# A change to a kernel

A Trainium2 kernel in Tile for eight cores. Each change is traced through the code before it is run; then its result is given, and at the end why.

## The inputs

From the reference program:

~~~python
D_MODEL = 1024
BATCH = 1
SEQ = 512
DEPTH = 2
HEAD_DIM = 64
ROPE_DIMS = HEAD_DIM // 4
ROPE_THETA = 500000.0
Q_BLOCK = 128
CONV_W = 3
CONV_WIDTH = 512
DIFF_HEADS = 4
DIFF_V_DIM = 2 * HEAD_DIM
NSA_HEADS = 8
NSA_GROUPS = 2
NSA_HPG = NSA_HEADS // NSA_GROUPS
CMP_BLOCK = 32
CMP_STRIDE = 16
SEL_BLOCK = 64
SEL_TOPK = 16
N_LOCAL_SEL = 2
WINDOW = 512
PHI_HIDDEN = 128
BRANCH_WIDTH = 512
N_BRANCHES = 3
D_FF = 2816
ALPHA = (2 * DEPTH) ** 0.25
BETA = (8 * DEPTH) ** -0.25
LN_EPS = 1e-5
NEG = -1e30
BIG = 1e30
COL_SIZES = (CONV_WIDTH, CONV_WIDTH, CONV_WIDTH,
             DIFF_HEADS * 2 * HEAD_DIM, DIFF_HEADS * 2 * HEAD_DIM, DIFF_HEADS * DIFF_V_DIM,
             NSA_HEADS * HEAD_DIM, 6 * NSA_GROUPS * HEAD_DIM, N_BRANCHES * NSA_HEADS,
             N_BRANCHES * D_MODEL)
D_IN = sum(COL_SIZES)
SPLIT_POINTS = tuple(int(c) for c in np.cumsum(COL_SIZES)[:-1])
kernel_name = 'hybrid_conv_diffattn_nsa_trunk'
_drawn_inputs = setup_float32
def setup_float32(seed: int = 0) -> dict:
    key = jax.random.key(0)
    k = jax.random.split(key, 20)
    def nrm(kk, shape, scale):
        return jax.random.normal(kk, shape, jnp.float32) * scale
    return {
        'x': nrm(k[0], (BATCH, SEQ, D_MODEL), 1.0),
        'w_in': nrm(k[1], (DEPTH, D_MODEL, D_IN), D_MODEL ** -0.5),
        'conv_a_w': nrm(k[2], (DEPTH, CONV_W, CONV_WIDTH), CONV_W ** -0.5),
        'diff_lambda': nrm(k[3], (DEPTH, 4, HEAD_DIM), 0.1),
        'diff_subln': 1.0 + nrm(k[4], (DEPTH, DIFF_V_DIM), 0.02),
        'nsa_cmp_pos': nrm(k[5], (DEPTH, 2, CMP_BLOCK, HEAD_DIM), 0.1),
        'nsa_phi_w1': nrm(k[6], (DEPTH, 2, CMP_BLOCK * HEAD_DIM, PHI_HIDDEN), (CMP_BLOCK * HEAD_DIM) ** -0.5),
        'nsa_phi_w2': nrm(k[7], (DEPTH, 2, PHI_HIDDEN, HEAD_DIM), PHI_HIDDEN ** -0.5),
        'w_branch': nrm(k[8], (DEPTH, N_BRANCHES, BRANCH_WIDTH, D_MODEL), BRANCH_WIDTH ** -0.5),
        'w_o': nrm(k[9], (DEPTH, D_MODEL, D_MODEL), BETA * D_MODEL ** -0.5),
        'ln1_g': 1.0 + nrm(k[10], (DEPTH, D_MODEL), 0.02),
        'ln1_b': nrm(k[11], (DEPTH, D_MODEL), 0.02),
        'ffn_w_up': nrm(k[12], (DEPTH, D_MODEL, 2 * D_FF), D_MODEL ** -0.5),
        'ffn_conv_w': nrm(k[13], (DEPTH, CONV_W, 2 * D_FF), CONV_W ** -0.5),
        'ffn_conv_b': nrm(k[14], (DEPTH, 2 * D_FF), 0.02),
        'ffn_w_down': nrm(k[15], (DEPTH, D_FF, D_MODEL), BETA * D_FF ** -0.5),
        'ln2_g': 1.0 + nrm(k[16], (DEPTH, D_MODEL), 0.02),
        'ln2_b': nrm(k[17], (DEPTH, D_MODEL), 0.02),
    }
def setup_float32(seed=0):
    import zlib
    import numpy as np
    out = dict(_drawn_inputs(seed))
    spreads = {}
    factors = {'diff_lambda': 6.817, 'diff_subln': 8.0, 'nsa_cmp_pos': 8.0, 'ffn_conv_b': 5.922}
    for name, (base, spread) in spreads.items():
        noise = np.random.default_rng([zlib.crc32(name.encode()), seed]).standard_normal(out[name].shape)
        drawn = base * np.exp(spread * noise) if base else spread * noise
        out[name] = __import__('jax').numpy.asarray(drawn.astype(out[name].dtype))
    for name, factor in factors.items():
        out[name] = (out[name] * factor).astype(out[name].dtype)
    return out
def setup_inputs():
    return {k: jnp.asarray(v).astype(jnp.bfloat16) for k, v in setup_float32(0).items()}
~~~

## The kernel

This version passes the check below. Parts that the changes do not touch are left out, as marked.

~~~python
import math
import ml_dtypes
import numpy as np
import concourse.bass as bass
from concourse import mybir
AF = mybir.ActivationFunctionType
ALU = mybir.AluOpType
AX = mybir.AxisListType
BF = mybir.dt.bfloat16
F32 = mybir.dt.float32
S = 512
D = 1024
DEPTH = 2
DFF = 2816
FC = DFF // 8
ALPHA = (2 * DEPTH) ** 0.25
EPS = 1e-5
NEGM = -1e30
NCMP = 31
ZC = 547
ALL8 = ("core_a", "core_b", "hbm")
DBG = None
def input_shard_spec():
    return {
        "conv_a_w": (None, None, ALL8),
        "w_branch": (None, None, None, ALL8),
        "w_o": (None, None, ALL8),
        "ffn_w_down": (None, ALL8, None),
    }
# ... lines 30 to 68 left out
def kernel(tc, ins, outs):
    nc = tc.nc
    out = outs[0]
    V, A, P, T = nc.vector, nc.scalar, nc.gpsimd, nc.tensor
# ... lines 73 to 84 left out
    NTB, NTP, NTF = tb.shape[1], tp.shape[2], tf.shape[1]
    def dbg(name, ap):
        if DBG is not None:
            DBG(nc, name, ap)
    from contextlib import ExitStack
    with ExitStack() as es:
# ... lines 91 to 96 left out
        def MM():
            return pmm.tile([128, 512], F32, tag="mm", name="mm")
        TT = MM
        cb = cpool.tile([128, NTB], BF, name="cb")
        xt = one.tile([128, 4, D], BF, tag="xt", name="xt")
# ... lines 102 to 105 left out
        cp = cpool.tile([128, NTP], BF, name="cp")
        cf = cpool.tile([128, NTF], F32, name="cf")
# ... lines 108 to 112 left out
        nhalf = cpool.tile([128, 2], F32, name="nhalf")
        V.memset(nhalf[:], -0.5)
        yR = [xpool.tile([128, 8, 384], BF, name=f"yR{h}") for h in range(2)]
        mdh = [xpool.tile([128, 4096], BF, name=f"mdh{h}") for h in range(2)]
# ... lines 117 to 119 left out
        gR = [[xpool.tile([128, 8, 256], BF, name=f"gR{n}{h}") for h in range(2)] for n in range(2)]
        sR = [[xpool.tile([128, 8, 4], F32, name=f"sR{n}{h}") for h in range(2)] for n in range(2)]
        cR = [xpool.tile([128, 8, 192], BF, name=f"cR{h}") for h in range(2)]
# ... lines 123 to 126 left out
        def seg(l, off, wd):
            return w_in[l][:, bass.ds(off, wd)].rearrange("(k p) c -> p k c", p=128)
        def loads(l, s, which, gated):
            def go(dst, src):
                if gated[0]:
                    z = dst
                    while len(z.shape) > 2:
                        z = z[:, 0]
                    V.memset(z[0:1, 0:1], 0.0)
                nc.sync.dma_start(out=dst, in_=src)
            if "wt" in which:
                s.wt = wpool.tile([128, 8, ZC], BF, tag="wt", name=f"wt{l}")
# ... lines 139 to 155 left out
            if "w1" in which:
                s.w1 = wpool.tile([128, 32, 128], BF, tag="w1", name=f"w1_{l}")
                s.w2 = wpool.tile([128, 2, 64], BF, tag="w2", name=f"w2_{l}")
# ... lines 159 to 165 left out
            if "wg" in which:
                s.wg = wpool.tile([128, 8, 384], BF, tag="wg", name=f"wg{l}")
# ... lines 168 to 170 left out
            if "br" in which:
                wac = wpool.tile([128, 8, 128], BF, tag="wac", name=f"wac{l}")
                wb = wpool.tile([128, 4, 128], BF, tag="wb", name=f"wb{l}")
                wo = wpool.tile([128, 8, 128], BF, tag="wo", name=f"wo{l}")
# ... lines 175 to 183 left out
            if "ffn" in which:
                wu = wpool.tile([128, 8, 768], BF, tag="wu", name=f"wu{l}")
                wd_ = wpool.tile([128, 3, D], BF, tag="wd", name=f"wd{l}")
# ... lines 187 to 204 left out
        L = [St() for _ in range(DEPTH)]
# ... lines 206 to 217 left out
        ones_f = cpool.tile([1, 128], F32, name="ones_f")
        V.memset(ones_f[:], 1.0)
        flg = cpool.tile([128, 3], F32, name="flg")
        cch = cpool.tile([128, 3, 4, 16], F32, name="cch")
        sch = cpool.tile([128, 3, 4, 16], F32, name="sch")
# ... lines 223 to 225 left out
        r1 = one.tile([1, 2 * 192], BF, name="r1")
        P.dma_start(out=r1[:], in_=ins["conv_a_w"].rearrange("l j c -> (l j c)").rearrange("(a f) -> a f", a=1))
        posr = one.tile([32, 2, 2, 64], BF, name="posr")
        P.dma_start(out=posr[:], in_=ins["nsa_cmp_pos"].rearrange("l v j d -> j l v d"))
        lr = one.tile([1, 2, 4, 64], BF, name="lr")
        P.dma_start(out=lr[:], in_=ins["diff_lambda"].rearrange("(a l) v d -> a l v d", a=1))
        rows = one.tile([128, 128], BF, name="rows")
# ... lines 233 to 237 left out
        rows2 = one.tile([8, 2, FC], BF, name="rows2")
# ... lines 239 to 245 left out
        gbo = [cpool.tile([2, 2, 128], BF, name=f"gbo{n}") for n in range(2)]
# ... lines 247 to 252 left out
        gbf = cpool.tile([2, D], BF, name="gbf")
# ... lines 254 to 264 left out
        prm = cpool.tile([128, 128], F32, name="prm")
        fpr = cpool.tile([128, 6, 8], F32, name="fpr")
        gbT = cpool.tile([128, 2, 2, 8, 2], BF, name="gbT")
        caw = cpool.tile([128, 2, 3, 64], BF, name="caw")
        nlam = cpool.tile([128, 2], F32, name="nlam")
        slg = cpool.tile([128, 2], F32, name="slg")
        posT = cpool.tile([128, 2, 32], BF, name="posT")
        diag = [cpool.tile([128, 6, 3, 128], BF, name=f"dg{l}") for l in range(2)]
        def own(ln, gb, l):
            i = 64 + 2 * (2 * ln + gb) + l
            return prm[:, i : i + 1]
        gh = cpool.tile([128, 2], F32, name="gh")
        def fconv(l, au, j, t):
            i = 3 * l + j if j < 3 else 6 + l
            return fpr[:, 3 * au + t, i : i + 1]
        nl = one.tile([1, 2], F32, name="nl")
        def params0():
            lp = one.tile([1, 2, 2, 64], F32, name="lp")
            lr4 = lr[:].rearrange("a l (v w) d -> a l v w d", w=2)
            V.tensor_tensor(lp[:], lr4[:, :, :, 0, :], lr4[:, :, :, 1, :], ALU.mult)
            ls = one.tile([1, 2, 2], F32, name="ls")
            V.tensor_reduce(ls[:], lp[:], AX.X, ALU.add)
            A.activation(ls[:], ls[:], AF.Exp)
            V.tensor_tensor(nl[:], ls[:, :, 1], ls[:, :, 0], ALU.subtract)
            for l in range(2):
                li = 0.8 - 0.6 * math.exp(-0.3 * l)
                V.tensor_scalar(nl[:, l : l + 1], nl[:, l : l + 1], -li, None, ALU.add)
        def params1():
            pt = TT()
            T.matmul(pt[:, 0:384], ones_b[0:1, :], r1[:], start=True, stop=True)
            T.matmul(pt[:, 384:386], ones_f[0:1, :], nl[:], start=True, stop=True)
            for l in range(2):
                T.matmul(pt[:, 400 + 32 * l : 432 + 32 * l], posr[:, l].rearrange("j v d -> j (v d)"), ident[0:32, 0:32], start=True, stop=True)
            V.tensor_copy(caw[:], pt[:, 0:384].rearrange("p (l j c) -> p l j c", l=2, j=3))
            V.tensor_copy(nlam[:], pt[:, 384:386])
            V.tensor_copy(posT[:], pt[:, 400:464].rearrange("p (l j) -> p l j", l=2))
# ... lines 301 to 322 left out
        def make_diag(l):
            for t in range(6):
                for j in range(3):
                    if j == 1:
                        V.tensor_scalar(diag[l][:, t, j, :], ident, fconv(l, t // 3, j, t % 3), None, ALU.mult)
                    else:
                        A.activation(diag[l][:, t, j, :], ident, AF.Copy, scale=fconv(l, t // 3, j, t % 3))
                yield
        pfq = [iter(())]
        def bcast(dst, src, pfn=4, a2a=False):
            sem = cc.sems[semi[0]]
            semi[0] += 1
            if a2a:
                cc.remote_dma_broadcast_einops(dst, src, remote_sem=sem, rearrange="R p S f -> S p R f")
            else:
                cc.remote_dma_broadcast_einops(dst, src, remote_sem=sem, repeat="R p f -> S p R f")
            cc.wait_inc(sem, 16, acquire=[dst])
            for _ in range(pfn):
                next(pfq[0], None)
        class Norm:
            def __init__(self, l, n, h, col=True):
                self.col = col
                st = work.tile([128, 2, 2], F32, tag="st", name="st")
                V.tensor_reduce(st[:].rearrange("p b s -> p (b s)"), sR[n][h][:].rearrange("p r s -> p s r"), AX.X, ALU.add)
                m2 = work.tile([128, 2], F32, tag="m2", name="m2")
                V.tensor_tensor(m2[:], st[:, :, 0], st[:, :, 0], ALU.mult)
                ve = work.tile([128, 2], F32, tag="ve", name="ve")
                V.scalar_tensor_tensor(ve[:], st[:, :, 1], EPS, m2[:], ALU.add, ALU.subtract)
                self.rstd = work.tile([128, 2], F32, tag="rstd", name="rstd", bufs=4)
                P.tensor_tensor(self.rstd[:], ve[:], nhalf[:, 0:2], ALU.pow)
                self.nsb = work.tile([128, 2, 3], BF, tag="nsb", name="nsb", bufs=4)
# ... lines 354 to 356 left out
            def fin(self):
# ... lines 358 to 367 left out
                self.rows = work.tile([2, 256], BF, tag="lnr", name="lnr", bufs=4)
                V.tensor_copy(self.rows[:], pt[0:2, 256:512])
                if self.col:
                    self.bc = work.tile([128, 256], F32, tag="lbc", name="lbc", bufs=4)
                    A.copy(self.bc[:], pt[:, 0:256])
        def gw(dst, w, ln, l, ncol):
# ... lines 374 to 376 left out
            gc = one.tile([128, 9, 2], BF, tag="gc", name="gc")
# ... lines 378 to 395 left out
        def resid_send(l, n, h, ps, scale):
            r = work.tile([128, 256], BF, tag="r", name="r")
            rg = work.tile([128, 256], BF, tag="rg", name="rg", bufs=4)
            sq = work.tile([128, 256], BF, tag="sq", name="sq")
# ... lines 400 to 409 left out
            def send():
                pt = TT()
                for b in range(2):
                    T.matmul(pt[:, 2 * b : 2 * b + 1], r[:, 128 * b : 128 * b + 128], ones_b[:, 0:1], start=True, stop=True)
                    T.matmul(pt[:, 2 * b + 1 : 2 * b + 2], sq[:, 128 * b : 128 * b + 128], ones_b[:, 0:1], start=True, stop=True)
                ss = work.tile([128, 4], F32, tag="ss4", name="ss4", bufs=4)
                V.tensor_scalar(ss[:], pt[:, 0:4], 1.0 / D, None, ALU.mult)
                bcast(sR[n][h][:], ss[:], (4 + 2 * h) if n else 6 * (1 - h))
            return rg, send
        evi = [0]
        def evac(dst, src, sc=None):
            evi[0] += 1
            if evi[0] % 2:
                if sc is None:
                    V.tensor_copy(dst, src)
                else:
                    V.tensor_scalar(dst, src, sc, None, ALU.mult)
            else:
                A.activation(dst, src, AF.Copy, scale=1.0 if sc is None else sc)
        def layer_tiles(l):
            s = L[l]
            s.vsw = one.tile([128, 4, 2, 65], BF, tag="vsw", name="vsw")
            s.vd = one.tile([128, 4, 129], BF, tag="vd", name="vd")
            s.zc = one.tile([128, 4, 195], BF, tag="zc", name="zc")
            P.memset(s.vsw[:, :, :, 64:65], 1.0)
            P.memset(s.vd[:, :, 128:129], 1.0)
            s.kdT = one.tile([128, 512], BF, tag="kdT", name="kdT")
            s.qdT = one.tile([128, 256], BF, tag="qdT", name="qdT")
            s.kswT = one.tile([128, 512], BF, tag="kswT", name="kswT")
            s.nqT = one.tile([128, 512], BF, tag="nqT", name="nqT")
            s.kcvT = one.tile([128, 512], BF, tag="kcvT", name="kcvT")
            s.yt = one.tile([128, 4, 128], BF, tag="yt", name="yt")
            s.up = one.tile([128, 4, 3, 64], BF, tag="up", name="up")
            s.ng = one.tile([128, 4, 3], F32, tag="ng", name="ng")
            s.tg = one.tile([128, 3, 512], BF, tag="tg", name="tg")
            s.oc = one.tile([128, 4, 64], F32, tag="oc", name="oc")
            s.hb = one.tile([128, 2], F32, tag="hb", name="hb")
            s.hg = one.tile([128, 2, NCMP], BF, tag="hg", name="hg")
            s.kcc = one.tile([64, NCMP], BF, tag="kcc", name="kcc")
            s.xa = work.tile([128, 512], BF, tag="xa", name="xa")
# ... lines 450 to 454 left out
        def ffn_tiles(l):
            s = L[l]
            s.hbuf = one.tile([128, 6, 514], BF, tag="xt", name="hbuf")
            P.memset(s.hbuf[:, :, 0:2], 0.0)
            s.xb = work.tile([128, 512], BF, tag="xa", name="xb")
            s.gbu = one.tile([2, 768], BF, tag="gbu", name="gbu")
            return gw(s.gbu, s.ffn[0], 0, l, 768)
        def fold_in(l):
            s = L[l]
            s.gbz = one.tile([2, ZC], BF, name="gbz")
            s.gbg = one.tile([2, 384], BF, name="gbg")
            yield from gw(s.gbz, s.wt, 1, l - 1, ZC)
            yield from gw(s.gbg, s.wg, 1, l - 1, 384)
        def ropes():
            for i in range(3):
                cb4, sb4 = (t[:, i].rearrange("p (h u) d -> p h u d", h=2) for t in (cch, sch))
                V.tensor_scalar(cb4, c6[:, :, 0:2], -1.0, flg[:, i : i + 1], ALU.add, ALU.mult)
                V.tensor_scalar(sb4, s6[:, :, 0:2], flg[:, i : i + 1], None, ALU.mult)
            V.tensor_scalar(cch[:], cch[:], 1.0, None, ALU.add)
        def Z(l, h):
# ... lines 475 to 477 left out
            zs = work.tile([128, 960], BF, tag="zs", name="zs")
# ... lines 479 to 481 left out
            def mm(pt, b, c0=0, c1=352, k0=0, k1=8):
                for k in range(k0, k1):
                    T.matmul(
                        pt[:, c0:c1], xh[:, k, 128 * b : 128 * b + 128], s.wt[:, k, c0:c1],
                        start=(k == 0 and c0 == 0), stop=(k == 7 and l == 0), skip_group_check=(l == 0),
                    )
            def mc(pt, b, k0=0, k1=8):
                for k in range(k0, k1):
                    T.matmul(
                        pt[:, 256 * b : 256 * b + 195], xh[:, k, 128 * b : 128 * b + 128], s.wt[:, k, 352:547],
                        start=(k == 0 and b == 0), stop=(k == 7 and l == 0), skip_group_check=True,
                    )
            def ln(o, b, c0, c1):
                if l > 0:
                    T.matmul(o, s.nin[h].rows[:, 128 * b : 128 * b + 128], s.gbz[:, c0:c1], start=False, stop=True, skip_group_check=c0 > 0)
                    return s.nin[h].rstd[:, b : b + 1]
                return None
            def close(pt, b):
                sc = ln(pt[:, 0:352], b, 0, 352)
                def ev(dst, src):
                    if b == 0:
                        V.tensor_scalar(dst, src, 1.0 if sc is None else sc, None, ALU.mult)
                    else:
                        A.activation(dst, src, AF.Copy, scale=1.0 if sc is None else sc)
# ... lines 506 to 511 left out
            def rope(z, c, sn, n):
                ta = work.tile([128, 6, 16], F32, tag="ropa", name="ropa", bufs=1).rearrange(n, b=2)
                tb2 = work.tile([128, 6, 16], F32, tag="ropb", name="ropb", bufs=1).rearrange(n, b=2)
                V.tensor_tensor(ta, z[..., 0:16], c, ALU.mult)
                V.tensor_tensor(tb2[..., 0:8], z[..., 8:16], sn[..., 0:8], ALU.mult)
                V.tensor_tensor(tb2[..., 8:16], z[..., 0:8], sn[..., 8:16], ALU.mult)
                V.tensor_tensor(z[..., 0:16], ta, tb2, ALU.add)
# ... lines 519 to 562 left out
        def ZT(l, h):
            s = L[l]
            vsw, vd = s.vsw, s.vd
            hs = slice(256 * h, 256 * h + 256)
            cf_ = cR[h][:].rearrange("p r f -> p (r f)")
            hf_ = hR[h].rearrange("p r f -> p (r f)")
            def gt(b, i):
                return cf_[:, bass.DynSlice(pid_t // 4 * 768 + (256 * i + b), 128, step=2)]
            def ht(b, q):
                return hf_[:, bass.ds(pid_t // 2 * 768 + (384 * q + 128 * b), 128)]
            p0, p1 = MM(), MM()
            for b in range(2):
                T.matmul(p0[:, 128 * b : 128 * b + 128], gt(b, 0), ident, start=True, stop=True)
            V.tensor_copy(s.kcvT[:, hs], p0[:, 0:256])
            for b in range(2):
                T.matmul(p1[:, 128 * b : 128 * b + 128], s.zs[h][:, 704 + 128 * b : 832 + 128 * b], ident, start=True, stop=True)
            for b in range(2):
                T.matmul(p1[:, 256 + 128 * b : 384 + 128 * b], gt(b, 1), ident, start=True, stop=True)
            A.copy(s.nqT[:, hs], p1[:, 0:256])
            A.copy(s.kswT[:, hs], p1[:, 256:512])
            yield
            p2, p3 = MM(), MM()
            for b in range(2):
                T.matmul(p2[:, 64 * b : 64 * b + 64], ht(b, 0), sel, start=True, stop=True)
            for b in range(2):
                T.matmul(p3[:, 128 * b : 128 * b + 128], ht(b, 1), ident, start=True, stop=True)
            V.tensor_copy(s.qdT[:, 128 * h : 128 * h + 128], p2[:, 0:128])
            A.copy(s.kdT[:, hs], p3[:, 0:256])
            V.tensor_copy(
                vsw[:, 2 * h : 2 * h + 2, :, 0:64],
                cf_[:, bass.ds(pid_v // 4 * 768 + 512, 256)].rearrange("p (w d b) -> p b w d", w=2, b=2),
            )
            hv = hf_[:, bass.ds(pid_v // 2 * 768, 768)].rearrange("p (q f) -> p q f", q=2)[:, :, 256:384]
            V.tensor_copy(vd[:, 2 * h : 2 * h + 2, 0:128].rearrange("p b (q d) -> p b q d", q=2), hv.rearrange("p q (b d) -> p b q d", b=2))
            yield
        def XA(l, h):
            s = L[l]
            hs = slice(256 * h, 256 * h + 256)
            pt = MM()
            if l == 0:
                for b in range(2):
                    T.matmul(pt[:, 128 * b : 128 * b + 128], xt[:, 2 * h + b, bass.ds(pid_t * 128, 128)], ident, start=True, stop=True)
                A.activation(s.xa[:, hs], pt[:, 0:256], AF.Copy, scale=2.0 * ALPHA)
            else:
                T.matmul(pt[:, 0:256], ident, L[l - 1].rg2[h][:], start=True, stop=False)
                T.matmul(pt[:, 0:256], gbo[1][:, l - 1, :], s.nin[h].rows[:], start=False, stop=True)
                V.scalar_tensor_tensor(s.xa[:, hs], pt[:, 0:256], 2.0 * ALPHA, s.nin[h].bc[:], ALU.mult, ALU.mult)
        def CONV(l, h):
            s = L[l]
            zc, up = s.zc, s.up
            uu = work.tile([128, 2, 64], BF, tag="uu", name="uu")
            V.tensor_tensor(uu[:], zc[:, 2 * h : 2 * h + 2, 64:128], zc[:, 2 * h : 2 * h + 2, 128:192], ALU.mult)
            for b in range(2):
                V.tensor_tensor(
                    up[:, 2 * h + b], uu[:, b].unsqueeze(1).broadcast_to([128, 3, 64]), caw[:, l], ALU.mult
                )
            yield
            pt = MM()
            for b in range(2):
                B = 2 * h + b
                po = pt[:, 64 * b : 64 * b + 64]
                T.matmul(po, ident, up[:, B, 2, :], start=True, stop=False)
                T.matmul(po, sh1, up[:, B, 1, :], start=False, stop=False)
                if B > 0:
                    T.matmul(po, cr1, up[:, B - 1, 1, :], start=False, stop=False)
                    T.matmul(po, cr2, up[:, B - 1, 0, :], start=False, stop=False)
                T.matmul(po, sh2, up[:, B, 0, :], start=False, stop=True)
            V.tensor_tensor(
                s.yt[:, 2 * h : 2 * h + 2, 0:64],
                pt[:, 0:128].rearrange("p (b c) -> p b c", b=2),
                zc[:, 2 * h : 2 * h + 2, 0:64],
                ALU.mult,
            )
            ngh = s.ng[:, 2 * h : 2 * h + 2]
            A.activation(ngh, zc[:, 2 * h : 2 * h + 2, 192:195], AF.Tanh, scale=0.5)
            V.tensor_scalar(ngh, ngh, 0.5, 0.5, ALU.mult, ALU.add)
        def CMP(l, h):
# ... lines 640 to 658 left out
            vcc = work.tile([NCMP, 65], BF, tag="vcc", name="vcc")
# ... lines 660 to 668 left out
            for b in range(2):
                B = B0 + b
                T.matmul(p4[:, b, :], s.nqT[0:64, 128 * B : 128 * B + 128], s.kcc[:, 0:n1], start=True, stop=False)
                T.matmul(p4[:, b, :], ident, cmpm[:, B, 0:n1], start=False, stop=True)
            mx = work.tile([128, 2], F32, tag="cmx", name="cmx")
            V.tensor_reduce(mx[:], p4, AX.X, ALU.max)
            sc_ = work.tile([128, 2, NCMP], F32, tag="csc", name="csc")
            V.tensor_tensor(sc_[:, :, 0:n1], p4, mx[:].unsqueeze(2).broadcast_to([128, 2, n1]), ALU.subtract)
            pc = work.tile([128, 2, NCMP], BF, tag="cpc", name="cpc")
# ... lines 678 to 682 left out
            pcT = work.tile([NCMP, 256], BF, tag="pcT", name="pcT")
# ... lines 684 to 689 left out
            rc = work.tile([128, 2], F32, tag="crc", name="crc")
# ... lines 691 to 695 left out
        def ATT(l, h):
            s = L[l]
            ys = work.tile([128, 384], BF, tag="ys", name="ys")
            units = [(0, 2 * h), (0, 2 * h + 1), (1, 0)]
            def par_(u):
                kind, B = u
                if kind == 0:
                    return s.nqT, slice(128 * B, 128 * B + 128), s.kswT, B + 1
                return s.qdT, slice(128 * h, 128 * h + 128), s.kdT, 2 * (h + 1)
            def S_(u):
# ... lines 706 to 714 left out
                nm = work.tile([128, 2], BF, tag="nm", name="nm", bufs=3)
# ... lines 716 to 718 left out
            def ST_(u, nm):
# ... lines 720 to 738 left out
                pT = work.tile([128, 2, 512], BF, tag="pT", name="pT")
# ... lines 740 to 742 left out
            def AV_(u, pT):
# ... lines 744 to 753 left out
                cs = work.tile([128, 2], F32, tag="cs", name="cs")
                V.reciprocal(cs[:], po2[:, :, dv - 1])
                if u[0] == 0:
                    B = u[1]
                    V.tensor_tensor(cs[:], cs[:], s.ng[:, B, 1:3], ALU.mult)
                    t1 = work.tile([128, 64], F32, tag="t1", name="t1")
# ... lines 760 to 763 left out
                t1 = work.tile([128, 128], F32, tag="t1d", name="t1d")
                V.tensor_scalar(t1[:], po2[:, 1, 0:128], cs[:, 1:2], None, ALU.mult)
                od = work.tile([128, 128], F32, tag="od", name="od")
                V.scalar_tensor_tensor(od[:], po2[:, 0, 0:128], cs[:, 0:1], t1[:], ALU.mult, ALU.add)
                sq = work.tile([128, 128], F32, tag="sqd", name="sqd")
                ssd = work.tile([128, 1], F32, tag="ssd", name="ssd")
                A.activation(sq[:], od[:], AF.Square, accum_out=ssd[:])
                return od, ssd
            def RMS(od, ssd):
                V.tensor_scalar(ssd[:], ssd[:], 1.0 / 128, EPS, ALU.mult, ALU.add)
                P.tensor_tensor(ssd[:], ssd[:], nhalf[:, 0:1], ALU.pow)
                ob = work.tile([128, 128], BF, tag="ob", name="ob")
                V.tensor_scalar(ob[:], od[:], ssd[:], None, ALU.mult)
                return ob
            def OUT(u, ob):
                pt = TT()
                if u[0] == 0:
                    b = u[1] - 2 * h
                    T.matmul(pt[:, 0:128], s.yt[:, u[1], :], ident, start=True, stop=True)
                    evac(ys[:, 128 * b : 128 * b + 128], pt[:, 0:128])
                else:
                    T.matmul(pt[:, 0:128], ob[:], ident, start=True, stop=True)
                    V.tensor_scalar(ys[:, 256:384], pt[:, 0:128], slg[:, l : l + 1], None, ALU.mult)
# ... lines 787 to 831 left out
                    A.activation(tt, tt, AF.Tanh, scale=0.5)
                else:
                    A.activation(tt, p2, AF.Tanh, scale=0.5)
                yield
        def BR(l, h):
            s = L[l]
            wac, wb, wo = s.br
            y = yR[h]
            gs = slice(256 * h, 256 * h + 256)
            pab, pcx = MM(), MM()
            pa, pb = pab[:, 0:256], pab[:, 256:512]
            for r in range(8):
                T.matmul(pa, wac[0:64, r, :], y[0:64, r, 0:256], start=(r == 0), stop=(r == 7))
                T.matmul(pcx[:, 0:256], wac[64:128, r, :], y[64:128, r, 0:256], start=(r == 0), stop=(r == 7))
            for hh in range(4):
                T.matmul(
                    pb.rearrange("p (i q) -> p i q", q=2), wb[:, hh, :],
                    y[:, 2 * hh : 2 * hh + 2, 256:384].rearrange("p q i -> p i q"), start=False, stop=(hh == 3), skip_group_check=True,
                )
            ms = []
            for g, pp in ((0, pa), (2, pcx), (1, pb)):
                m = work.tile([128, 256], BF, tag=f"m{g}", name=f"m{g}")
                V.scalar_tensor_tensor(m[:], s.tg[:, g, gs], 1.0, pp[:, 0:256], ALU.add, ALU.mult)
                ms.append(m)
                if g == 2:
                    V.tensor_tensor(ms[0][:], ms[0][:], ms[1][:], ALU.add)
            mo = work.tile([128, 256], BF, tag="mo", name="mo")
            V.tensor_tensor(mo[:], ms[0][:], ms[2][:], ALU.add)
            bcast(mR[h], mo[:], 2 - h)
            dbg(f"mo{l}{h}", mo[:])
        late = []
        def stats():
            while late:
                late.pop(0)()
        def WO(l, h):
            s = L[l]
            pt = MM()
            T.matmul(pt[:, 0:256], ident, s.xa[:, 256 * h : 256 * h + 256], start=True, stop=False)
            for r in range(8):
                T.matmul(pt[:, 0:256], s.br[2][:, r, :], mR[h][:, r, :], start=False, stop=(r == 7))
            s.rg1[h], send = resid_send(l, 0, h, pt[:, 0:256], 0.5)
            dbg(f"rg1{l}{h}", s.rg1[h][:])
            late.append(send)
        def FFN(l, h):
            s = L[l]
            wu, wd = s.ffn
            hbuf = s.hbuf
            hs = slice(256 * h, 256 * h + 256)
            xh = gR[0][h]
            ff = work.tile([128, 3, 256], BF, tag="ff", name="ff")
            ga = work.tile([128, 3, 256], BF, tag="ga", name="ga")
            def uo(t, q0=0, q1=2, pt=None):
                pt = pt or MM()
                for q in range(q0, q1):
                    for k in range(8):
                        c = 384 * q + 128 * t
                        T.matmul(
                            pt[:, 256 * q : 256 * q + 256], wu[:, k, c : c + 128], xh[:, k, :],
                            start=(k == 0 and q == 0), stop=False, skip_group_check=True,
                        )
                return pt
            def uc(pt, t):
                nrm = s.nmid[h]
                for q in range(2):
                    c = 384 * q + 128 * t
                    T.matmul(pt[:, 256 * q : 256 * q + 256], s.gbu[:, c : c + 128], nrm.rows[:], start=False, stop=True, skip_group_check=True)
                V.tensor_tensor(
                    hbuf[:, t : t + 4 : 3, 2 + 256 * h : 258 + 256 * h], pt[:].rearrange("p (q f) -> p q f", q=2),
                    nrm.bc[:].unsqueeze(1).broadcast_to([128, 2, 256]), ALU.mult,
                )
            def cv(t):
                pt = MM()
                for q in range(2):
                    for j in range(3):
                        T.matmul(
                            pt[:, 256 * q : 256 * q + 256], diag[l][:, 3 * q + t, j, :], hbuf[:, 3 * q + t, 256 * h + j : 256 * h + j + 256],
                            start=(j == 0), stop=(j == 2),
                        )
                A.activation(ga[:, t, :], pt[:, 0:256], AF.Gelu, bias=fconv(l, 0, 3, t))
                V.scalar_tensor_tensor(ff[:, t, :], pt[:, 256:512], fconv(l, 1, 3, t), ga[:, t, :], ALU.add, ALU.mult)
            p = []
            for t in range(3):
                if t == 2:
                    p.append(uo(t, 0, 1))
                    s.nmid[h].fin()
                    uo(t, 1, 2, p[2])
                    break
                p.append(uo(t))
                if t == 0:
                    s.nmid[h] = Norm(l, 0, h)
                yield
            for t in range(3):
                uc(p[t], t)
            yield
            pt = TT()
            T.matmul(pt[:, 0:256], ident, s.rg1[h][:], start=True, stop=False)
            T.matmul(pt[:, 0:256], gbo[0][:, l, :], s.nmid[h].rows[:], start=False, stop=True)
            V.scalar_tensor_tensor(s.xb[:, hs], pt[:, 0:256], ALPHA, s.nmid[h].bc[:], ALU.mult, ALU.mult)
            for t in range(3):
                cv(t)
                yield
            ds = work.tile([128, 8, 256], BF, tag="ds", name="ds")
            pts = []
            def dn(i, t):
                kt = 128 if t < 2 else 96
                for q in range(2):
                    c = 128 * (2 * i + q)
                    T.matmul(
                        pts[i][:, 256 * q : 256 * q + 256], wd[0:kt, t, c : c + 128], ff[0:kt, t, :],
                        start=(t == 0 and q == 0), stop=(t == 2), skip_group_check=True,
                    )
            for i in range(4):
                pts.append(MM())
                dn(i, 0)
                dn(i, 1)
                if i == 1:
                    yield
            yield
            for i in range(4):
                dn(i, 2)
                evac(ds[:, 2 * i : 2 * i + 2, :], pts[i][:].rearrange("p (q f) -> p q f", q=2))
            bcast(dR[h], ds[:], 6, a2a=True)
            dbg(f"ds{l}{h}", ds[:])
            dbg(f"xb{l}{h}", s.xb[:, hs])
            yield
        def RED(l, h):
            s = L[l]
            pt = MM()
            T.matmul(pt[:, 0:256], ident, s.xb[:, 256 * h : 256 * h + 256], start=True, stop=False)
            for r in range(8):
                T.matmul(pt[:, 0:256], ident, dR[h][:, r, :], start=False, stop=(r == 7))
            s.rg2[h], send = resid_send(l, 1, h, pt[:, 0:256], 1.0)
            dbg(f"rg2{l}{h}", s.rg2[h][:])
            late.append(send)
        def FIN(h):
            xh = gR[1][h]
            pts = []
            for i in range(4):
                b, c = divmod(i, 2)
                pt = MM()
                for k in range(4):
                    T.matmul(
                        pt[:, 128 * k : 128 * k + 128], xh[:, 4 * c + k, 128 * b : 128 * b + 128], ident,
                        start=(k == 0), stop=True, skip_group_check=True,
                    )
                pts.append(pt)
                if i == 0:
                    nrm = Norm(DEPTH - 1, 1, h, col=False)
                    yield
            nrm.fin()
            yield
            for b in range(2):
                ob = work.tile([128, D], BF, tag="fin", name="fin")
                for c in range(2):
                    pt = pts[2 * b + c]
                    T.matmul(pt[:], nrm.rows[:, 128 * b : 128 * b + 128], gbf[:, 512 * c : 512 * c + 512], start=False, stop=True, skip_group_check=True)
                    cs = slice(512 * c, 512 * c + 512)
                    B = 2 * h + b
                    dst = out[0, 128 * B : 128 * B + 128, cs]
                    if c:
                        V.tensor_scalar(ob[:, cs], pt[:], nrm.rstd[:, b : b + 1], None, ALU.mult)
                        nc.sync.dma_start(out=dst, in_=ob[:, cs])
                    else:
                        A.activation(ob[:, cs], pt[:], AF.Copy, scale=nrm.rstd[:, b : b + 1])
                        nc.scalar.dma_start(out=dst, in_=ob[:, cs])
            yield
        from itertools import chain
        def once(f):
            f()
            yield
        def seq(*parts):
            return chain.from_iterable(once(p) if callable(p) else p for p in parts)
        def drain(*parts):
            for _ in seq(*parts):
                pass
        def weave(dense, sparse, n=1):
            for _ in dense:
                for _ in range(n):
                    next(sparse, None)
        def both(dense, other, n=1):
            for _ in dense:
                for _ in range(n):
                    next(other, None)
                yield
        def at(dense, events):
            todo = list(events)
            for i, _ in enumerate(dense):
                for e in [e for e in todo if e[0] == i + 1]:
                    todo.remove(e)
                    e[1]()
                yield
            for e in todo:
                e[1]()
        M = mybir.EngineType
        es.enter_context(tc.manual_schedule(engines={M.PE, M.Activation, M.DVE, M.Pool}))
        def sparse(l, h):
            c, a = CMP(l, h), ATT(l, h)
            cv_ = CONV(l, h)
            next(cv_)
            yield
            for step in (c, cv_), (a,), (c, a), (c,), (a,), (c,), (c,), (a,), (a,), (a,):
                for g in step:
                    next(g, None)
                yield
        def rr(a, b, stop=False):
            while True:
                n = 0
                for g in (a, b):
                    try:
                        next(g)
                    except StopIteration:
                        if stop and g is a:
                            return
                        continue
                    n += 1
                    yield
                if not n:
                    return
        fold = iter(())
        for l in range(DEPTH):
            last = l + 1 == DEPTH
            layer_tiles(l)
            sa, sb = sparse(l, 0), sparse(l, 1)
            if l == 0:
                late0[0] = True
                pfq[0] = chain(first, loads(0, L[0], ("wg", "br"), late0), loads(0, L[0], ("ffn",), late0))
                params0()
                ropes()
                drain(at(Z(0, 0), [(3, params1)]))
                XA(0, 0)
                drain(at(Z(0, 1), [(3, params2)]))
                XA(0, 1)
                dg = make_diag(0)
                g0, g1 = both(G(0, 0), dg), both(G(0, 1), dg)
                za, zb = ZT(0, 0), ZT(0, 1)
                next(za)
                next(sa)
                next(sa)
                drain(za)
                next(sa)
                next(sa)
                next(zb)
                next(sa)
                drain(zb)
            else:
                drain(at(Z(l, 0), [(1, lambda: drain(fold)), (3, lambda: RED(l - 1, 1)), (4, stats)]))
                XA(l, 0)
                g0, g1 = G(l, 0), G(l, 1)
                za, zb = ZT(l, 0), ZT(l, 1)
                next(g0)
                next(za)
                next(sa)
                next(g0)
                next(sa)
                drain(za)
                next(sa)
                drain(g0)
                drain(pfq[0])
                weave(Z(l, 1), sa)
                XA(l, 1)
                next(g1)
                next(sa)
                next(zb)
                next(g1)
                drain(zb)
            drain(pfq[0])
            fill = chain(g0, g1) if l == 0 else iter(())
            for i, _ in enumerate(rr(sa, sb, True)):
                if i % 2:
                    next(fill, None)
            drain(g0)
            nl_ = l + 1
            pfq[0] = iter(()) if last else chain(
                loads(nl_, L[nl_], ("wt", "wg", "w1", "br"), [True])
            )
            fg = ffn_tiles(l)
            next(g1, None)
            next(sb, None)
            BR(l, 0)
            next(fg)
            next(sb, None)
            next(g1, None)
            next(sb, None)
            next(fg, None)
            WO(l, 0)
            drain(fg, g1)
            if l == 0:
                drain(dg)
            next(sb, None)
            stats()
            next(sb, None)
            dg = iter(()) if last else make_diag(1)
            weave(at(FFN(l, 0), [(3, lambda: BR(l, 1)), (7, lambda: WO(l, 1)), (8, stats)]), sb, 2)
            drain(sb)
            fold = iter(()) if last else seq(dg, fold_in(l + 1))
            weave(at(FFN(l, 1), [(3, lambda: RED(l, 0)), (4, stats)]), fold, 1)
            if not last:
                pfq[0] = chain(pfq[0], loads(nl_, L[nl_], ("ffn",), [True]))
        f0 = FIN(0)
        next(f0)
        next(f0)
        RED(DEPTH - 1, 1)
        stats()
        drain(f0)
        drain(FIN(1))
~~~

## The check

Each version is built for the chip and then run in the instruction-level simulator with its race detector on. The run must end, and the outputs must be finite and agree with the reference within bounds. A version can fail by a data race, a semaphore race, a deadlock, NaN or inf, wrong values, a read of memory that it has not written, or a refusal by the build. The simulator fills memory that was never written with NaN and refuses most reads of bytes that still belong to an earlier tile. Tile gives a tile its slot at its first write; tiles of one tag take their slots in the order in which the code first writes them, while other ready work may be reordered; a deadlock over slots is found when the kernel is built. The race detector takes semaphore waits and drains, with what follows from them, as order. Queue order serves between TensorE's matmuls and transposes, except in the row-tile case below; on another engine it does not order a compute instruction's write after an earlier compute instruction's read, whatever the distance. It also counts as data races, when nothing orders them, two engines on one PSUM bank and 32-partition quadrant, reads included; two matmuls from different row tiles of one tiling mode into one bank and quadrant; and two Pool instructions in which different Q7 cores both read or both write the same 16 partitions, the cores being counted from each operand's start partition. A wait on an engine's compute instruction covers its earlier compute instructions. Most reads of SBUF or PSUM bytes last written under another tensor's name are refused, padding included.

## Change 1, to the kernel above

~~~diff
--- before.py
+++ after.py
@@ -1029,7 +1029,11 @@
             cv_ = CONV(l, h)
             next(cv_)
             yield
-            for step in (c, cv_), (a,), (c, a), (c,), (a,), (c,), (c,), (a,), (a,), (a,):
+            if l + h == 0:
+                order = (cv_, a), (a,), (c, a), (c,), (c,), (c,), (c,), (a,), (a,), (a,)
+            else:
+                order = (c, cv_), (a,), (c, a), (c,), (a,), (c,), (c,), (a,), (a,), (a,)
+            for step in order:
                 for g in step:
                     next(g, None)
                 yield
@@ -1066,8 +1070,8 @@
                 za, zb = ZT(0, 0), ZT(0, 1)
                 next(za)
                 next(sa)
+                drain(za)
                 next(sa)
-                drain(za)
                 next(sa)
                 next(sa)
                 next(zb)
~~~

### Trace

1. Hunk one alters `sparse`. For l=0, h=0 the step list becomes `(cv_, a), (a,), (c, a), (c,), (c,), (c,), (c,), (a,), (a,), (a,)`; every other pair keeps the old list. It touches the emission order of CMP, ATT and the second half of CONV: their `work` tags, `mm` PSUM tiles, `s.yt`, `s.ng`, `s.oc`, `s.kcc`. Hunk two moves `drain(za)` before the second `next(sa)` of layer 0, which touches `qdT`, `kdT`, `vsw`, `vd`. No shape, index, semaphore or tile is new.

2. Counts. The old list has c in steps 1, 3, 4, 6, 7 (five) and a in 2, 3, 5, 8, 9, 10 (six). The new one has c in 3, 4, 5, 6, 7 (five) and a in 1, 2, 3, 8, 9, 10 (six), with cv_ once in each. The list still has ten steps. `rr(sa, sb, True)` stops when sa ends, so its trip count and the `fill` trips are unchanged. No part of a generator is lost.

3. Order by hand, numbering parts. Old: za1, cv1, c1+cv2, za2, a1, c2+a2, zb1, c3, zb2, then in rr: a3, sb, c4, sb, c5, sb, a4. New: za1, cv1, za2, cv2+a1, a2, c1+a3, zb1, c2, zb2, then: c3, sb, c4, sb, c5, sb, a4. Thus c1 falls behind a1 and a2, c2 and c3 fall behind a3, and za2 moves ahead of c1 and cv2. From step 6 of sa the old order holds.

4. Do a1 to a3 read anything not yet written? `par_` names `nqT` and `kswT` for kind 0, written in za1 by `A.copy(s.nqT[:, hs], p1[:, 0:256])` and its neighbour. For kind 1 it names `qdT` and `kdT`, written in za2. For h=0 the key blocks number B+1, at most 2, or 2*(h+1)=2, all in the first 256 columns. `vsw` and `vd` halves for h=0 are also za2. `drain(za)` now precedes every a, so these operands are present under their own names.

5. Does ATT take something from CONV? AV_ reads `s.ng[:, B, 1:3]`, and OUT reads `s.yt[:, u[1], :]`. cv2 writes `ngh` and columns 0:64 of `yt`. In the new first step the tuple is `(cv_, a)`, so cv2 precedes a1. Closed. CONV for B=0 and B=1 needs only `up[:, 0..1]` from cv1.

6. Does ATT take CMP's `s.oc` in a3? This is the only value from CMP to ATT whose order could matter: a3 formerly had c1 to c3 ahead, and now has only c1. The read in AV_ and the write at CMP's end are in left-out lines. The printed CMP order is kcc, scores `p4`, maximum, `csc`, `cpc`, `pcT`, `crc`; the output stands after all of them. The old order emitted c4 and c5 after a3 and before a4, so an a3 reading an output of c4 or c5 would already have read unwritten memory. Only an `oc` write at or before c3 leaves room for a failure, and then at least the last two c calls would be idle. The printed lines give no such early write.

7. Does CMP suffer from being later? c1 reads `kcvT` from za1 and its w1 weights, all emitted earlier still. zb1 now comes before c2, and writes `s.kcvT[:, 256:512]` and the same halves of `nqT` and `kswT`. For h=0 the queries are B=0 and 1, columns 0:256. Any overlap of reads and writes is ordered by Tile, and first-half bytes are not overwritten.

8. Can slots deadlock? Tags `nm`, `pT`, `cs`, `t1` belong to ATT and `cmx`, `csc`, `cpc`, `pcT`, `crc`, `vcc` to CMP; each generator's own order is unchanged, and sb's first c and a still follow sa's steps 6 and 7. The shared tag is `mm`. Between c1 and c2 there are now a3 and zb1 where cv2, za2 and a1 stood. Between a3 and a4 come extra c2, c3 and the zb tiles; p0 to p3 are copied out before zb's yields. Whether a tile is held over a3's yield is in left-out lines, as is the pool's size. No printed line shows a hold that fills the pool.

9. Races: Tile derives the waits from accesses in the new order, banks included. No semaphore or broadcast moves: `bcast` calls are in none of the reordered printed parts, and the waits on `hR` and `cR` belong to Z, before this block. No operand changes engine or memory.

10. Weighing: the riskiest access is a3 ahead of c2 and c3, which the placement of c4 and c5 after a3 in the old list largely closes; PSUM holding is the second risk. Arithmetic is unchanged, and the version is forecast to pass.

Verdict before the run: it passes the check (chance of passing: 86 in 100).

### Result

The version passed the check.

## Why change 1 passed

A near version read memory that it had not written, or went out of bounds:

~~~text
concourse.bass_interp.WorkerFailure: Worker process crashed during simulation: 1 (exit code 1), 2 (exit code 1), 3 (exit code 1), 5 (exit code 1), 7 (exit code 1), 8 (exit code 1)
Worker 1 raised RuntimeError: Attempt to read data for sbuf tensor qdT_277 (id: 55) accessed memory that's uninitialized
(The other workers' errors are in this exception's `raised`, and on stderr.)
~~~

From that version to this one:

~~~diff
--- before.py
+++ after.py
@@ -1071,6 +1071,6 @@
                 next(za)
                 next(sa)
+                drain(za)
                 next(sa)
-                drain(za)
                 next(sa)
                 next(sa)
~~~

The easiest place to break was the first `ATT` part of `sa`. The new list starts `(cv_, a)`, so the second `next(sa)` already emits it. Its unit `(1, 0)` uses `s.qdT` and `s.kdT` through `par_`. The writer is `V.tensor_copy(s.qdT[:, 128 * h : 128 * h + 128], p2[:, 0:128])`, after the first `yield` of `ZT`, so `next(za)` alone does not emit it. Here `drain(za)` stands before that `next(sa)`.

In the near version `drain(za)` came one call later. Only the CONV opening, its second part and the first ATT part followed `next(za)` by then. CONV names `zc`, `up`, `caw`, `yt` and `ng`, so the `qdT_277` read belongs to that ATT part; which instruction, the message does not say. Tile derives dependencies from accesses in the order the code emits them, so a read emitted before its only writer waits for nothing. The message supplies the refusal of unwritten bytes.

In the kernel before the change, the step before `drain(za)` was `(c, cv_)`, with no `a`, which protected it. `cv_` also stands before `a` in the new tuple, so `s.ng` and `s.yt` are written before ATT reads them.

On a chip. No chip run of this version is shown, and a pass in the simulator leaves that open.

The trace in hindsight. The forecast was right. Step 4 decided it: it put the writers of `qdT` and `kdT` in the second part of `ZT` and found that `drain(za)` precedes every `a`. The near run confirms that this was the live hazard.

One clause of step 9 is wrong: the waits on `hR` and `cR` do not stand in Z. `cc.wait_inc` in `bcast` only declares that the count will come and holds no engine; the later reads of the buffer named in `acquire=` do the waiting. Those reads are in `ZT`, and its second part, which reads `hR`, is among the parts that moved. The outcome does not change, because each such read still waits for its count. 

Step 6 rested on left-out lines of CMP and AV_ for where `s.oc` is written and read; step 8 on unprinted pool size and holds; steps 7 and 9 placed the weights' loads and the `cR` and `hR` broadcasts without printed lines. The pass settles those doubts for this version: no slot deadlock at the build, and no unwritten read in the simulator. A later `drain(za)` was the tested alternative; a placement of `c` other than the old and the new one is not run.

To carry over. When a generator step that reads a tile is moved earlier in the emission, check that the generator parts holding the writes of the bytes it reads are drained before it, not merely started.
